# A change to a kernel

A Trainium2 kernel in raw Bass. Each change is traced through the code before it is run; then its result is given, and at the end why.

## The inputs

From the reference program:

~~~python
D_MODEL = 1024
BATCH = 1
SEQ = 512
DEPTH = 2
A_HEADS = 4
A_HEAD_DIM = 128
D_A = A_HEADS * A_HEAD_DIM
CHUNK = 128
B_GROUPS = 4
D_B = D_MODEL - D_A
B_CONV = 3
D_IN_AB = 2 * D_A + 3 * D_B
D_RNN = D_MODEL
LRU_HEADS = 8
LRU_HEAD_DIM = D_RNN // LRU_HEADS
C_CONV = 4
LRU_C = 8.0
N_GROUPS = 4
EXPERTS_PER_GROUP = 8
N_EXPERTS = N_GROUPS * EXPERTS_PER_GROUP
TOP_K = 2
D_EXPERT = 512
MOE_BLOCK = 128
N_EVEN = (DEPTH + 1) // 2
N_ODD = DEPTH // 2
EPS = 1e-6
CHUNK_2 = 64
Q_BLOCK = 128
NEG = -1e30
FOX_HEADS = 4
FOX_DIM = 64
DIFF_HEADS = 4
DIFF_QK = 64
DIFF_V = 2 * DIFF_QK
MLA_HEADS = 4
MLA_NOPE = 64
MLA_ROPE = 32
MLA_V = 64
MLA_Q_RANK = 256
MLA_KV_RANK = 128
ROPE_THETA = 10000.0
D_FF = 2816
CONV_W = 3
MIX_WIDTH = FOX_HEADS * FOX_DIM + DIFF_HEADS * DIFF_V + MLA_HEADS * MLA_V
IN_COLS = sum(IN_SIZES)
_drawn_inputs = setup_inputs
def setup_inputs(seed=0):
    out = dict(first_inputs(seed))
    for name, value in second_inputs(seed + 1).items():
        if name != "x":
            out[name + "_2"] = value
    return out
def setup_inputs(seed=0):
    import zlib
    import numpy as np
    out = dict(_drawn_inputs(seed))
    spreads = {}
    factors = {'c_b_a': 8.0,
     'c_b_x': 7.112,
     'moe_b_rg': 4.892,
     'diff_norm_g_2': 4.125,
     'q_norm_g_2': 8.0,
     'kv_norm_g_2': 8.0,
     'ln2_g_2': 3.183,
     'conv_b_2': 3.207}
    for name, (base, spread) in spreads.items():
        noise = np.random.default_rng([zlib.crc32(name.encode()), seed]).standard_normal(out[name].shape)
        drawn = base * np.exp(spread * noise) if base else spread * noise
        out[name] = __import__('jax').numpy.asarray(drawn.astype(out[name].dtype))
    for name, factor in factors.items():
        out[name] = (out[name] * factor).astype(out[name].dtype)
    return out
~~~

## The kernel

This version passes the check below. Parts that the changes do not touch are left out, as marked.

~~~python
import math
from contextlib import ExitStack
import numpy as np
import concourse.bass as bass
from concourse import mybir
F32 = mybir.dt.float32
F32R = mybir.dt.float32r
BF16 = mybir.dt.bfloat16
I32 = mybir.dt.int32
ALU = mybir.AluOpType
ACT = mybir.ActivationFunctionType
AX = mybir.AxisListType.X
P = 128
T = 512
NT = T // P
D = 1024
KD = D // P
NE = 32
CAP = 64
EPS = 1e-6
NEG = -1e30
UNIT = 2048
NRAW = 4
NSPLIT = 6
WORK_WORDS = 24576
EXTRA = (18432, 20480, 22528)
SLOTS = tuple(WORK_WORDS + UNIT * i for i in range(NRAW + NSPLIT)) + EXTRA
EXPERT_RINGS = ((12, 10, 11, 0, 1, 2, 3, 5, 6, 7, 8, 9, 4), (0, 1, 2, 3, 10, 11, 12, 5, 6, 7, 8, 9, 4))
NRING = len(SLOTS)
PAIRS = NE // 2
NOVER = T // CAP - 1
TAIL = 4
ALL_BANKS, SCORE_BANKS, OTHER_BANKS = tuple(range(8)), (0, 1, 2, 3), (4, 5, 6, 7)
TURN_BANKS, PIECE_BANK = (4, 5, 6), (7,)
BLOCKS = (3, 1, 2, 0)
PACK = [
    ("norm_mix_g", 16), ("b_conv_w", 12), ("a_ws_b", 4), ("c_conv_w", 32), ("c_conv_b", 8),
    ("c_b_a", 8), ("c_b_x", 8), ("c_lambda", 8), ("ln1_g_2", 16), ("ln2_g_2", 16), ("conv_w_2", 264),
    ("conv_b_2", 88), ("q_norm_g_2", 4), ("kv_norm_g_2", 2), ("norm_ffn_g", 16),
]
PCOL = {}
for _name, _n in PACK:
    PCOL[_name] = sum(n for _, n in PACK[:len(PCOL)])
NPACK = sum(n for _, n in PACK)
CONST = [
    ("ident", 128), ("tri", 128), ("trii", 128), ("ones", 128), ("fold", CAP), ("cos", 64),
    ("sin", 64), ("iota", CAP), ("iota32", 32), ("thr", NOVER), ("restart4", 16), ("restart8", 32),
    ("identb", 64), ("causalb", 64), ("blockb", 64), ("nearb", 256), ("far_q", 256), ("far_k", 192),
]
CCOL = {}
for _name, _n in CONST:
    CCOL[_name] = sum(n for _, n in CONST[:len(CCOL)])
NCONST = sum(n for _, n in CONST)
INS = [
    "x", "norm_ffn_g", "norm_final_g", "ab_w_in", "a_ln_g", "a_ws", "ab_w_out", "c_w_in", "c_w_a", "c_w_x", "c_w_out",
    "moe_b_rg", "moe_b_re", "moe_w_gate", "moe_w_up", "moe_w_down",
    "w_in_2", "fgate_b_2", "lam_q1_2", "lam_k1_2", "lam_q2_2", "lam_k2_2", "diff_norm_g_2", "w_uq_2", "w_ukv_2",
    "w_o_2", "w_up_2", "w_down_2", "final_g_2",
]
class Signal:
    def __init__(self, nc, name):
        self.h = nc.alloc_semaphore("s_" + name)
        self.n = self.base = 0
class Lane:
    def __init__(self, engine):
        self.e = engine
        self.passed = {}
        self.turn = {}
    def wait_ge(self, signal, k):
        self.wait_total(signal, signal.base + k)
    def wait_total(self, signal, n):
        if n > self.passed.get(signal, 0):
# ... lines 73 to 87 left out
        self.full, self.free = Signal(nc, name + "_full"), Signal(nc, name + "_free")
        self.banks = []
# ... lines 90 to 94 left out
class Banks:
    def __init__(self, nc, PE):
        self.t = [nc.alloc_psum_tensor(f"ps{i}", [P, 512], F32) for i in range(8)]
        self.owner = [None] * 8
        self.PE, self.among, self.last = PE, ALL_BANKS, {ALL_BANKS: 7}
    def take(self, kind, among=None):
        among = among or self.among
        i = self.last[among] = among[(among.index(self.last.get(among, among[-1])) + 1) % len(among)]
        if self.owner[i]:
            before, k = self.owner[i]
            self.PE.wait_total(before.free, k)
        kind.banks.append(self.t[i])
        self.owner[i] = (kind, len(kind.banks))
        return self.t[i]
    def skip(self, n):
        self.last[ALL_BANKS] = (self.last[ALL_BANKS] + n) % 8
class Rows:
    def __init__(self, XN, before, hi, lo, gain):
        self.XN, self.before, self.hi, self.lo, self.gain = XN, before, hi, lo, gain
        self.H = (lambda k: hi[:, k, :], lambda k: lo[:, k, :])
        self.done = {}
class Unit:
    def __init__(self, n, parts, split, first, slot, arrived, earlier):
        self.n, self.parts, self.split, self.first = n, parts, split, first
        self.slot, self.arrived, self.earlier = slot, arrived, earlier
        self.width = sum(k * cols for k, cols, _ in parts)
class Weights:
    def __init__(self, nc, SP, S, V, G, at):
        self.SP, self.S, self.V, self.G = SP, S, V, G
        half = UNIT // 2
        self.raw = [at(o, UNIT) for o in SLOTS]
        self.hi_ = [at(SLOTS[NRAW + i], half, dt=F32R) for i in range(NSPLIT)]
        self.lo_ = [at(SLOTS[NRAW + i] + half, half, dt=F32R) for i in range(NSPLIT)]
        self.s_raw = [nc.alloc_semaphore(f"s_raw{i}") for i in range(len(SLOTS))]
        self.count = [0] * len(SLOTS)
        self.holder = [None] * len(SLOTS)
        self.whi = Signal(nc, "whi")
        self.wlo = (Signal(nc, "wlo_dve"), Signal(nc, "wlo_pool"))
        self.consumed = Signal(nc, "w_consumed")
        self.units, self.of, self.halves, self.half_earlier = [], {}, [], []
        self.consumed_at, self.raw_consumed_at, self.vacated = {}, {}, {}
        self.n_loaded = self.n_dense = self.n_expert = self.limit = 0
# ... lines 137 to 143 stand in the diff
            self.n_expert += 1
        else:
            slot = self.n_dense % NRAW
            self.n_dense += 1
        self.count[slot] += 16 * sum(len(pieces) for _, _, pieces in parts)
        u = Unit(len(self.units), parts, split, len(self.halves), slot, self.count[slot], self.holder[slot])
        self.holder[slot] = u
        self.units.append(u)
        self.of.setdefault(key, []).append(u)
        if split:
# ... lines 154 to 160 stand in the diff
                self.holder[NRAW + s % NSPLIT] = s
    def start_expert_ring(self, vacated):
        self.n_expert = 0
        self.ring = EXPERT_RINGS[vacated]
        for slot in range(NRAW + NSPLIT, len(SLOTS)):
            self.holder[slot] = (vacated, slot)
    def start_dense_ring(self):
        self.n_dense = 0
        self.ring_start = len(self.halves)
    def wait_low(self, lane, s):
        engine, n = self.low[s]
        lane.wait_total(self.wlo[engine], n)
    def wait_until_left(self, lane, holder):
        if holder is None:
            return
        if isinstance(holder, int):
            lane.wait_total(*self.consumed_at[holder])
        elif isinstance(holder, tuple):
            for signal, n in self.vacated[holder]:
                lane.wait_total(signal, n)
        elif holder.split:
            self.wait_low(lane, holder.first)
            self.wait_low(lane, holder.first + 1)
        else:
            lane.wait_total(*self.raw_consumed_at[holder.n])
    def load_up_to(self, n):
        SP = self.SP
        while self.n_loaded < min(n, len(self.units)):
            u = self.units[self.n_loaded]
            self.wait_until_left(SP, u.earlier)
            at = 0
            for k, cols, pieces in u.parts:
                v = self.raw[u.slot][:, at:at + k * cols].rearrange("p (k n) -> p k n", k=k)
                for c0, w, src in pieces:
                    SP.e.dma_start(v[:, :, c0:c0 + w], src).then_inc(self.s_raw[u.slot], 16)
                at += k * cols
            self.n_loaded += 1
    def half(self, s):
        u, h = self.halves[s]
        w = u.width // 2
        return self.raw[u.slot][:, h * w:h * w + w], self.hi_[s % NSPLIT][:, 0:w], self.lo_[s % NSPLIT][:, 0:w], u
# ... lines 202 to 220 left out
    def steps(self, key):
        us = self.of[key]
        n = 2 * len(us)
        return [(u.first + h, u.parts[0][0] // 2, 2 * i + h == n - 1) for i, u in enumerate(us) for h in range(2)]
def build(nc, A, pack, const, out, cap=CAP):
    with ExitStack() as ctx:
        ctx.enter_context(nc.allow_non_contiguous_dma(reason="small rows"))
        program(nc, A, pack, const, out)
def program(nc, A, pack, const, out):
    pe, act, dve, pool, sp = nc.tensor, nc.scalar, nc.vector, nc.gpsimd, nc.sync
    PE, S, V, G, SP = (Lane(e) for e in (pe, act, dve, pool, sp))
    banks = Banks(nc, PE)
# ... lines 233 to 267 left out
    W = Weights(nc, SP, S, V, G, at)
# ... lines 269 to 281 left out
    SPLITS = NSPLIT
# ... lines 283 to 299 left out
    ba, bv, bf, bx = handoff("bank_act"), handoff("bank_dve"), handoff("bank_feat"), handoff("bank_x")
    idle = handoff("idle")
    def tensor_busy(n, left=None, right=None):
        bank = banks.take(idle)
# ... lines 304 to 326 left out
    def vector_norm(apply, groups, turn=None):
        for c0, n in groups:
            vector_roots(c0, n, turn and turn + c0)
            for c in range(c0, c0 + n):
# ... lines 331 to 340 left out
    def tensor_half(rows, half):
        rows.done[half] = []
        for j in range(KD // 2):
            bank = banks.take(bf)
# ... lines 345 to 394 left out
    def tensor_features(src, nk, kind, rows=P):
        for k in range(nk):
            bank = banks.take(kind(k))
# ... lines 398 to 408 left out
            up(bf.free, dve.tensor_tensor(lo, bank[:, :], f32(hi), ALU.subtract))
        else:
            up(bf.free, dve.scalar_tensor_tensor(lo, bank[:, :], gain, f32(hi), ALU.mult, ALU.subtract))
    def tensor_first_product(rows, key, n, width, kind, feature=False):
        bs = {}
        def matmul(o, t, w, k, a, first, stop):
            at_ = o if feature else t
            if at_ not in bs:
                bs[at_] = banks.take(kind)
            if feature:
                return pe.matmul(bs[o][:, t], w[:, P * o:P * o + P], a(k)[:, t], start=first, stop=stop)
            return pe.matmul(bs[t][:, 0:width], a(k)[:, P * t:P * t + P], w, start=first, stop=stop)
        if not rows.done:
            tensor_half(rows, 0)
        steps = W.steps(key)
        for half in range(2):
            if feature:
                parts = [(o, slice(2 * P * half, 2 * P * half + 2 * P)) for o in range(n)]
            else:
                parts = [(0, 2 * half), (0, 2 * half + 1)]
            k = 0
            for s, nk, end in steps:
                hi, lo = (x.rearrange("p (k n) -> p k n", k=nk) for x in W.need(s, PE))
                for j in range(nk):
                    PE.wait_total(bf.free, rows.done[half][k // 2])
                    for o, t in parts:
                        for pi, (w, a) in enumerate(((hi, rows.H[0]), (hi, rows.H[1]), (lo, rows.H[0]))):
                            i = matmul(o, t, w[:, j, :], k, a, k == 0 and pi == 0, k == KD - 1 and pi == 2)
                        if k == KD - 1 and (half or not feature):
                            W.consumed_at[s] = (kind.full, up(kind.full, i))
                    if half == 0 and k == 3:
                        tensor_half(rows, 1)
                    k += 1
                if half and not end:
# ... lines 443 to 454 stand in the diff
        def bank_of(o):
            if o not in bs:
                bs[o] = banks.take(kind)
            return bs[o]
        k0 = 0
        steps = W.steps(key)
        for i, (s, nk, end) in enumerate(steps[:len(steps) - tail]):
            if between and s % 2 == 0:
                between(i // 2)
            hi, lo = (x.rearrange("p (k n) -> p k n", k=nk) for x in W.need(s, PE))
            for k in range(nk):
                if ready:
                    ready(k0 + k + 1)
                last = end and k == nk - 1
                for o in outs:
                    bank = bank_of(o)
                    for pi, (wp, ap) in enumerate(((hi, a[0]), (hi, a[1]), (lo, a[0]))):
                        first = i == 0 and k == 0 and pi == 0
                        stop = last and pi == 2
                        if feature:
                            ins = pe.matmul(bank[:, :], wp[:, k, P * o:P * o + P], ap(k0 + k), start=first, stop=stop)
                        else:
                            ins = pe.matmul(bank[:, 0:width], ap(k0 + k)[:, P * o:P * o + P], wp[:, k, :],
                                            start=first, stop=stop)
                    if last:
                        W.consumed_at[s] = (kind.full, up(kind.full, ins))
            if not end:
                W.consumed_at[s] = (W.consumed, up(W.consumed, ins))
            k0 += nk
        if tail:
            rows = []
            for s, nk, _ in steps[len(steps) - tail:]:
                hi, lo = (x.rearrange("p (k n) -> p k n", k=nk) for x in W.need(s, PE))
                rows += [(hi[:, k, :], lo[:, k, :], k0 + k) for k in range(nk)]
# ... lines 489 to 505 left out
    def scalar_product(key, evacuate=None, tail=0, second=None):
# ... lines 507 to 514 left out
    def vector_product(key, evacuate=None, tail=0, second=None):
# ... lines 516 to 523 left out
    def gpsimd_product(key, tail=0):
# ... lines 525 to 530 left out
    def sync_stage(key, ahead=NRAW):
# ... lines 532 to 546 left out
    def tensor_out(key, a, ready, between=None, ahead=None, amid=None):
# ... lines 548 to 559 left out
    def vector_out(key, apply, ahead, second=None):
        vector_product((key, 0), vector_add_to_x(0), second=second)
# ... lines 562 to 582 left out
    def scalar_last_product(key, tail, ahead=None):
# ... lines 584 to 591 left out
    def vector_last_product(key, tail, apply, ahead=None):
# ... lines 593 to 622 left out
    def sync_start():
        for c in range(NT):
            if c == 2:
                W.load_up_to(1)
            sp.dma_start(X[:, c, :], A["x"][0, P * c:P * c + P]).then_inc(s_x[c], 16)
# ... lines 628 to 650 left out
    def plan_ab():
        for s in (2, 3, 4, 1, 0):
            plan_cols(("ab", s), A["ab_w_in"][0], 512 * s, 512)
        plan_out("abo", A["ab_w_out"][0], order=(1, 0))
    def mixer_ab():
# ... lines 656 to 668 left out
        smalls = [(fgB[:, :, :], A["fgate_b_2"].partition_broadcast(P)),
                  (dnB[:, :, :], A["diff_norm_g_2"].partition_broadcast(P)),
                  (rbB[:, :, 0:4], A["moe_b_rg"].partition_broadcast(P)),
                  (rbB[:, :, 4:36], A["moe_b_re"].partition_broadcast(P))]
        def tensor():
# ... lines 674 to 676 left out
            tensor_product(("ab", 4), ALL4, 512, H, bv, feature=True)
            PE.wait_ge(ws_masked, 4)
            bank = banks.take(ba)
# ... lines 680 to 686 left out
            for h in range(4):
                bank = banks.take(bv)
                up(bv.full, pe.matmul(bank[:, :].rearrange("p (a b) -> p a b", a=4), WT[:, h, :],
                                      VV[:, :, P * h:P * h + P], start=True, stop=True))
            def transposes(ui):
                if ui == 1:
                    PE.wait_ge(bv.free, 8)
# ... lines 694 to 702 left out
        def scalar():
# ... lines 704 to 715 left out
            act.dma_start(WS[:, :, :], A["a_ws"][0].rearrange("h t s -> t h s")).then_inc(s_ws, 16)
            act.dma_start(lnB, A["a_ln_g"][0].partition_broadcast(P)).then_inc(s_ws, 16)
# ... lines 718 to 746 left out
            S.wait_ge(bv.free, 8)
# ... lines 748 to 751 left out
        def vector():
# ... lines 753 to 763 left out
            def gates():
                for m in range(4):
                    bank = bv.next(V)
                    V.wait_ge(ba.free, 8)
                    up(bv.free, dve.tensor_tensor(GC[:, m, :], bank[:, :], GC[:, m, :], ALU.mult))
            vector_product(("ab", 4), gates)
            V.wait_total(bv.free, bv.free.n)
# ... lines 771 to 793 left out
            for h in range(4):
                bank = bv.next(V)
                up(bv.free, dve.scalar_tensor_tensor(
# ... lines 797 to 820 left out
        W.vacated[0, 10] = [(bf.full, bf.full.base + KD + 4)]
        W.vacated[0, 11] = [(bv.full, bv.full.base + 8)]
        W.vacated[0, 12] = []
# ... lines 824 to 828 left out
    def plan_lru():
        w = A["c_w_in"][0]
        for s in range(2):
            plan_cols(("xr", s), w, 1024 + 512 * s, 512)
        for s in range(2):
            W.add("gates", [(4, 128, A[name][0][4 * s:4 * s + 4].rearrange("h i j -> i h j")) for name in ("c_w_a", "c_w_x")],
                  split=False)
            plan_cols(("gt", s), w, 512 * s, 512)
        plan_out("lruo", A["c_w_out"][0])
    def mixer_rglru(rows, late, last_square, last_norm):
# ... lines 839 to 851 left out
        def tensor():
            tensor_first_product(rows, ("xr", 0), 4, 512, ba, True)
            tensor_product(("xr", 1), ALL4, 512, H, ba, feature=True)
            for s in range(2):
                gates = W.of["gates"][s]
                wg = W.need_raw(gates, PE)[:, 0:1024].rearrange("p (g h j) -> p g h j", g=2, h=4)
                for h in HEADS[s]:
                    PE.wait_ge(x_conv, h + 1)
                    for g in range(2):
                        bank = banks.take(ba)
# ... lines 862 to 998 left out
        W.vacated[1, 10] = [(ylo, ylo.base + 4)]
        W.vacated[1, 11] = W.vacated[1, 12] = [(bx.full, bx.full.base + 8)]
# ... lines 1001 to 1009 left out
    def plan_moe(layer):
        wg, wu, wd = A["moe_w_gate"][layer], A["moe_w_up"][layer], A["moe_w_down"][layer]
        for p in range(PAIRS):
            for kind, w, kd, n in (("g", wg, KD, 512), ("u", wu, KD, 512), ("d", wd, 4, 1024)):
                for u in range(2):
                    for e in (2 * p, 2 * p + 1):
                        src = w[e].rearrange("(p k) n -> p k n", k=kd)[:, kd // 2 * u:kd // 2 * (u + 1), :]
                        W.add((kind, layer, p), [(kd // 2, n, src)], split=False, expert=True)
# ... lines 1018 to 1020 left out
    def load_moe(layer):
        act.dma_start(WR[:, :, :], A["router"][layer]).then_inc(s_wr[layer], 16)
        act.dma_start(GK[:, layer, :], A["norm_ffn_g"][layer].rearrange("(p k) -> p k", k=KD)).then_inc(s_wr[layer], 16)
# ... lines 1024 to 1032 left out
    def tensor_turn_rows(layer, kind, c, k0, nk):
        x_added(PE, layer, c, k0 // (KD // 2))
        bank = banks.take(kind)
# ... lines 1036 to 1045 left out
    def vector_turned(layer, c, k0, nk):
        bank = bv.next(V)
        up(bv.free, dve.tensor_copy(turned_to(layer, c, k0, nk), bank[:, 0:P * nk].rearrange("p (k t) -> p k t", k=nk)))
# ... lines 1049 to 1061 left out
    def tensor_turns_ahead(layer):
        mark["x", layer] = len(bx.banks) - 2 * NT + 1
        for c, kind in ((0, ba), (1, bv)):
            for k0 in (0, 4):
                tensor_turn_rows(layer, kind, c, k0, 4)
        for c, kind in ((2, ba), (3, bv)):
# ... lines 1068 to 1116 left out
    def moe(layer, last_square, last_norm, next_half, next_norm):
# ... lines 1118 to 1166 left out
        def tensor_fold(chunks):
            bank = banks.take(bv)
            for c in chunks:
                i = pe.matmul(bank[:, 36 * c:36 * c + 36], LT[:, P * c:P * c + P], cst("fold")[:, 0:36], start=True, stop=True)
            up(bv.full, i)
        def tensor_route():
            early, middle, last = banks.take(blt), banks.take(blt), banks.take(blt_last)
            tensor_router(layer, early, (0, 1), range(KD // 2))
            for k0 in (4, 6):
                tensor_turn_rows(layer, bv, 3, k0, 2)
# ... lines 1177 to 1187 left out
            bank = banks.take(bv)
# ... lines 1189 to 1194 left out
            up(bv.full, i)
        def tensor_first_gather():
            PE.wait_ge(pick_r, 2)
            PE.wait_total(hb, NT * (layer + 1))
            four = [(banks.take(ch), ch) for u in range(2) for ch in (bga, bgv)]
# ... lines 1200 to 1211 left out
        def tensor_gather(q, u):
            PE.wait_ge(pick_r, 2 * q + 2)
            for j, ch in enumerate((bga, bgv)):
                bank = banks.take(ch)
# ... lines 1216 to 1222 left out
        def tensor_slots(p):
            PE.wait_ge(gate3, 1)
            PE.wait_ge(pick, p + 1)
            bank = banks.take(bslot)
# ... lines 1227 to 1233 left out
        def tensor_expand(kind, ch, p):
            bank = banks.take(ch)
# ... lines 1236 to 1245 left out
        def tensor_hidden(p):
            PE.wait_ge(bu.free, p + 1)
            bank = banks.take(bhid)
# ... lines 1249 to 1251 left out
        def tensor_contract(p):
            PE.wait_ge(bhid.free, p + 1)
            two = [banks.take(bdown) for _ in range(2)]
            for u in range(2):
                us = W.of["d", layer, p][2 * u:2 * u + 2]
                w = [W.need_raw(x, PE)[:, :].rearrange("p (k n) -> p k n", k=2) for x in us]
                for n in range(2):
                    for k in range(2):
                        for e in range(2):
                            ins = pe.matmul(two[n][64 * e:64 * e + 64, :], HDT[:, 2 * u + k, 64 * e:64 * e + 64],
# ... lines 1262 to 1268 left out
        def tensor_combine(p, c, halves=(0, 1)):
# ... lines 1270 to 1272 left out
            for n in halves:
                bank = banks.take(bx)
# ... lines 1275 to 1374 left out
        def vector_route():
# ... lines 1376 to 1379 left out
            def logits(chunks):
                bank = bv.next(V)
# ... lines 1382 to 1384 left out
                return up(bv.free, ins)
            logits((0, 1))
            V.wait_total(bv.free, logits((2, 3)))
# ... lines 1388 to 1400 left out
            bank = bv.next(V)
# ... lines 1402 to 1425 left out
            V.wait_total(bv.free, up(bv.free, dve.tensor_copy(CNT, bank[:, 128:160])))
# ... lines 1427 to 1531 left out
        wg, wu, wd = A["moe_w_gate"][layer], A["moe_w_up"][layer], A["moe_w_down"][layer]
        with nc.If(nblocks > 0):
            with nc.Fori(0, nblocks):
# ... lines 1535 to 1551 left out
                def fetch(wsrc, kk):
                    sp.wait_ge(s_loop, n[0])
                    order = "e (k p) n -> p (e k) n" if kk == 4 else "e (p k) n -> p (e k) n"
                    src = wsrc[bass.ds(e, 1)].rearrange(order, p=P)
# ... lines 1556 to 1617 left out
                        i = pe.matmul(banks.t[2 * (c % 2) + m][:, :], STO[0:CAP, P * c:P * c + P],
                                      YO[0:CAP, 512 * m:512 * m + 512], start=True, stop=True)
                    step(i)
                    dve.wait_ge(s_loop, n[0])
                    for m in range(2):
                        x = X[:, c, 512 * m:512 * m + 512]
                        vs_(dve.tensor_tensor(x, banks.t[2 * (c % 2) + m][:, :], x, ALU.add))
                    act.wait_ge(s_loop, n[0])
                    step(act.activation(junk[:, :], X[:, c, :], ACT.Square, accum_out=SM[:, c:c + 1]))
                    act.wait_ge(s_loop, n[0])
                    step(act.activation(SM[:, c:c + 1], SM[:, c:c + 1], ACT.Sqrt, bias=ONE[:, 2:3], scale=1.0 / D))
                    act.wait_ge(s_loop, n[0])
                    if next_norm:
                        dve.wait_ge(s_loop, n[0])
                        vs_(dve.reciprocal(SM[:, c:c + 1], SM[:, c:c + 1]))
                        vs_(dve.tensor_scalar(XN_[1][:, c, :], X[:, c, :], SM[:, c:c + 1], None, ALU.mult))
                dve.wait_ge(s_loop, n[0])
                vs_(dve.tensor_scalar(BC, BC, 1.0, None, ALU.add))
                nc.all_engine_barrier(sems_to_clear=range(s_loop.num, s_loop.num + 2))
        if not next_norm:
            return late
        return late, lambda: scalar_squares(whole, (2, 3)), lambda: vector_norm(next_norm, ((2, 1), (3, 1)))
    bsc, bpt, bo, bpc = handoff("scores"), handoff("turned"), handoff("values"), handoff("pieces")
    lam_in, lam_out, nlam, ckv, q1k1, mx, rc, share, mixed, o_done, cum, cum_parts = (
        sig(n) for n in ("lam_in", "lam_out", "nlam", "ckv", "q1k1", "max", "recip", "share", "mixed", "o_done", "cum", "cum_parts"))
    OUT_ORDER = (1, 0)
    ROWS_OUT = [4 * u + k for u in OUT_ORDER for k in range(4)]
    FEATURES_OUT = (6, 7, 4, 5, 2, 3, 0, 1)
    def plan_att(i):
        w = A["w_in_2"][i]
        for u in range(2):
            r = w[512 * u:512 * u + 512].rearrange("(k p) n -> p k n", p=P)
            W.add(("mla", i), [(4, 420, ((0, 416, r[:, :, 2308:2724]), (416, 4, r[:, :, 768:772])))])
        plan_cols(("dq", i), w, 772, 512)
        W.add(("up", i), [(2, 384, A["w_uq_2"][i].rearrange("(k p) n -> p k n", p=P)),
# ... lines 1653 to 1659 stand in the diff
            return at(o - 12288 if rows.hi is HT_[1][0] and 12288 <= o < 20480 else o, *dims, dt=dt)
        O = at_(8192, 4, 1024)
        PBT = at_(12288, 4, 512)
        PB = [PBT[:, j, :] for j in range(4)]
        PTT = at_(14336, 4, 512)
        PTB = [PTT[:, j, :] for j in range(4)]
        VM = O[:, :, 0:256]
        Q1 = O[:, :, 256:640]
        K1 = O[:, :, 640:1024].rearrange("p c (h n) -> p c h n", h=4)
        CTT = at_(12288, 3, 512)
        ROT = at_(13824, 2, 4, 4, 16)
        KR = at_(14336, 4, 32)
        QT = at_(16384, 4, 512)
        KT = at_(18432, 4, 512)
        DQ = at_(20480, 4, 512)
        CM = at_(22528, 4, 384)
        DK = at_(22528, 4, 512)
        DV = at_(16384, 4, 512)
        SQ = at_(18944, 16, 128, dt=BF16)
        FQK = at_(20480, 4, 512)
        FV = at_(22528, 4, 256)
        CM6 = at_(15360, 2, 4, P, dt=BF16)
        LM = at_(24448, 2, 64)
        LQ = at_(19456, 4, 64)
        LF = sb_cum[:, 0:16].rearrange("p (c h) -> p c h", c=4)
        CU = sb_cum[:, 16:32].rearrange("p (c h) -> p c h", c=4)
        z = [sb_cum[:, 32 + 16 * j:48 + 16 * j] for j in range(3)]
        of_q, of_k = (CM6[:, j, :, :].rearrange("p c (h a b) -> p c h a b", h=4, b=2) for j in range(2))
        turned_q, turned_k = junk[:, 0:T], junk[:, T:2 * T]
        near_diff, far_q, far_k = (cst_bf16(name) for name in ("nearb", "far_q", "far_k"))
        lam_init = 0.8 - 0.6 * math.exp(-0.3 * i)
        up_unit = W.of[("up", i)][0]
        cos, sin = cst("cos").rearrange("p (c n) -> p c n", c=4), cst("sin").rearrange("p (c n) -> p c n", c=4)
        def ckv_gain(k):
            return col("q_norm_g_2", 2 * i + k) if k < 2 else col("kv_norm_g_2", i)
        mla_jobs = [(qc, "mla", h, QT[0:96, h, P * qc:P * qc + P], KT[0:96, h, :],
# ... lines 1696 to 1699 left out
        fox_jobs = [(qc, "fox", h, FQK[64 * (h % 2):64 * (h % 2) + 64, h // 2, P * qc:P * qc + P],
                     FQK[64 * (h % 2):64 * (h % 2) + 64, 2 + h // 2, :],
                     lambda j, h=h: FV[:, j, 64 * h:64 * h + 64], 64)
                    for two in range(2) for qc in BLOCKS for h in (2 * two, 2 * two + 1)]
        M_DIFF, M_FOX = len(mla_jobs), len(mla_jobs) + len(diff_jobs)
# ... lines 1705 to 1709 left out
        def turned_jobs(m, two):
            return [(m + k, job) for k, job in enumerate(two) if job[1] != "diff1"]
        jobs = mla_jobs + diff_jobs + fox_jobs
        N_STEPS = len(jobs) // 2
        DIFF_STEP, FOX_STEP = M_DIFF // 2, M_FOX // 2
        DV_STEP, FV_STEP = DIFF_STEP + 2, FOX_STEP + 3
        def pipeline(engine, at_step, steps):
            for p in steps:
                if p in at_step:
                    at_step[p]()
                for lag, part in engine:
                    for m in range(max(0, 2 * (p - 5)), min(2 * p + 2, len(jobs)), 2):
                        if m // 2 + (lag(m) if callable(lag) else lag) == p:
                            part(m, jobs[m:m + 2])
        def with_features(at_step, o_feature):
            for n in range(3):
                at_step[FOX_STEP + 5 + n] = lambda n=n: o_feature(FEATURES_OUT[2 * n:2 * n + 2])
            return at_step
        def rest_of_steps(engine):
            pipeline(engine, {}, range(N_STEPS, N_STEPS + 4))
        def tensor_scores(m, two):
            taken = [banks.take(bsc, SCORE_BANKS) for _ in two]
            for bank, (qc, _, _, q, k, _, _) in zip(taken, two):
                n = P * (qc + 1)
                pe.matmul(bank[:, 0:n], q, k[:, 0:n], start=True, stop=False)
            for bank, (qc, kind, h, _, _, _, _) in zip(taken, two):
                n = P * (qc + 1)
                if kind == "fox":
                    rows_ = slice(32 * h, 32 * h + 6)
                    pe.matmul(bank[:, 0:n], turned_q[rows_, P * qc:P * qc + P], turned_k[rows_, 0:n], start=False, stop=False)
                elif kind != "mla" and qc:
                    rows_ = slice(64 * int(kind[-1]), 64 * int(kind[-1]) + 3)
                    pe.matmul(bank[:, 0:n - P], far_q[rows_, P * h:P * h + P], far_k[rows_, T - n:T - P], start=False, stop=False)
            for bank, (qc, kind, h, _, _, _, _) in zip(taken, two):
                n = P * (qc + 1)
                near = {"mla": cst_bf16("blockb"), "fox": cst_bf16("causalb")}.get(kind, near_diff[:, P * h:P * h + P])
                up(bsc.full, pe.matmul(bank[:, n - P:n], cst_bf16("identb"), near, start=False, stop=True))
        def tensor_turn(m, two):
            for m, job in turned_jobs(m, two):
                if job[1] == "diff0":
                    PE.wait_ge(mixed, (m - M_DIFF) // 2 + 1)
                else:
                    PE.wait_ge(bsc.free, m + 1)
                bank = banks.take(bpt)
                for j in range(job[0] + 1):
# ... lines 1755 to 1760 stand in the diff
                bank = banks.take(bo)
                for j in range(qc + 1):
                    ins = pe.matmul(bank[:, 0:dv], PTB[n % 4][:, P * j:P * j + P], vals(j), start=(j == 0), stop=(j == qc))
                up(bo.full, ins)
        def tensor_pieces(key):
            steps = W.steps(key)
            def piece(o, ks, bank):
                for k in ks:
                    s, nk, _ = steps[k // (KD // len(steps))]
                    hi, lo = (x.rearrange("p (k n) -> p k n", k=nk)[:, k % nk, P * o:P * o + P] for x in W.need(s, PE))
                    for pi, (wp, ap) in enumerate(((hi, H[0]), (hi, H[1]), (lo, H[0]))):
                        ins = pe.matmul(bank[:, :], wp, ap(k), start=(k == 0 and pi == 0), stop=(k == KD - 1 and pi == 2))
                return (bpc.full, up(bpc.full, ins)) if ks[-1] == KD - 1 else None
            return piece
        def consume(key, done):
            for s, _, _ in W.steps(key):
                W.consumed_at[s] = done
        def tensor_o_features(ks):
            tensor_features(lambda c, j: O[:, c, P * ks[j]:P * ks[j] + P], len(ks), lambda k: bf)
        def tensor_o_feature(ks):
            PE.wait_ge(o_done, 4 * NT)
            tensor_o_features(ks)
        def tensor():
            tensor_first_product(rows, ("mla", i), 1, 420, ba)
# ... lines 1785 to 1790 stand in the diff
            PE.wait_ge(ba.free, 4 + 4 + 2)
            PE.wait_ge(bv.free, 1)
            for c in range(NT):
                bank = banks.take(ba)
                for k in range(2):
                    ins = pe.matmul(bank[:, 0:384], CTT[:, k, P * c:P * c + P], wq[:, k, :], start=(k == 0), stop=(k == 1))
                up(ba.full, ins)
                bank = banks.take(ba)
                n = up(ba.full, pe.matmul(bank[:, :], CTT[:, 2, P * c:P * c + P], raw[:, 768:1280], start=True, stop=True))
            W.raw_consumed_at[up_unit.n] = (ba.full, n)
            PE.wait_ge(cum, 1)
            bank = banks.take(bv)
            for c in range(NT):
                for j in range(c + 1):
# ... lines 1805 to 1818 stand in the diff
                bank = banks.take(ba)
                for j in range(2):
                    for c in range(NT):
                        ins = pe.transpose(bank[:, :].bitcast(BF16)[:, T * j + P * c:T * j + P * c + P], CM6[:, j, c, :],
                                           cst_bf16("identb"))
                up(ba.full, ins)
            def piece_rows(piece, o, ks, among=PIECE_BANK):
                if ks[0] == 0:
                    open_piece[o] = banks.take(bpc, among)
# ... lines 1828 to 1834 stand in the diff
                elif DIFF_STEP + 4 <= p < FOX_STEP:
                    n = p - DIFF_STEP - 4
                    if n % 3 < 2:
                        k = n // 3 * 2 + n % 3
                        piece_rows(queries[0], 0, range(k, k + 1))
                elif p == FOX_STEP:
                    piece_rows(queries[0], 1, range(4, KD))
                elif p in (FOX_STEP + 1, FOX_STEP + 2):
                    half = p - FOX_STEP - 1
                    done = piece_rows(queries[0], 3, range(4 * half, 4 * half + 4))
                    if half:
                        consume(("fqk", i), done)
            queries = []
            engine = (0, tensor_scores), (2, tensor_turn), (0, tensor_between), (3, tensor_values)
            def values_of_diff():
                banks.among = OTHER_BANKS
# ... lines 1851 to 1857 stand in the diff
                PE.wait_ge(bpc.free, 6)
# ... lines 1859 to 1866 stand in the diff
                                            FV_STEP: values_of_fox,
                                            FOX_STEP + 4: lambda: PE.wait_ge(bpc.free, 8)}, tensor_o_feature), range(N_STEPS))
            def rest(unit):
                if unit == 1:
                    banks.among = OTHER_BANKS
                    rest_of_steps(engine)
                    PE.wait_ge(bo.free, N_TURNS)
                    tensor_o_features(FEATURES_OUT[6:])
                    banks.among = ALL_BANKS
            def ready(n):
                PE.wait_total(bf.free, mark["o"] + 1 + max(FEATURES_OUT.index(k) for k in ROWS_OUT[:n]))
            banks.among = SCORE_BANKS
            tensor_out(("atto", i), [lambda k, f=f: f(ROWS_OUT[k]) for f in H], ready, rest,
                       ahead=lambda: tensor_half(next_rows, 0))
        def scalar_scores(m, two):
            for m, job in zip((m, m + 1), two):
                n = P * (job[0] + 1)
                bank = bsc.next(S)
                if m > 3:
                    S.wait_ge(bpt.full, turn_of(m - 4) + 1)
                S.wait_ge(mx, m + 1)
                up(bsc.free, act.activation(PB[m % 4][:, 0:n], bank[:, 0:n], ACT.Exp, bias=AT[:, m % 8:m % 8 + 1],
                                            accum_out=AT[:, 8 + m % 8:9 + m % 8]))
        def scalar_turn(m, two):
            for m, job in turned_jobs(m, two):
                n = P * (job[0] + 1)
                bank = bpt.next(S)
                turn = turn_of(m)
                if turn > 3:
                    S.wait_ge(bo.full, turn - 3)
                up(bpt.free, act.activation(PTB[turn % 4][:, 0:n], bank[:, 0:n], ACT.Copy))
        def squares_lag(m):
            return 3 if m == M_FOX - 2 else 4 if m >= M_FOX - 8 else 5
        def scalar_squares_of_values(m, two):
            qc, kind, h = two[0][:3]
            if kind == "diff0":
# ... lines 1903 to 1905 left out
        def scalar_piece(dst, o, scale=1.0):
            bank = bpc.next(S)
            up(bpc.free, act.activation(dst[:, o, :], bank[:, :], ACT.Copy, scale=scale))
# ... lines 1909 to 1911 left out
        def scalar():
            scalar_rows(rows, last_square, late, ahead)
            for j, nm in enumerate(("lam_q1_2", "lam_k1_2", "lam_q2_2", "lam_k2_2")):
                act.dma_start(LQ[:, j, :], A[nm][i].partition_broadcast(P)).then_inc(s_lq[i], 16)
# ... lines 1916 to 1921 left out
            scalar_product(("mla", i), cm_evacuate)
# ... lines 1923 to 1952 left out
            engine = (2, scalar_turn), (0, scalar_scores), (squares_lag, scalar_squares_of_values)
            behind_dk, behind_fqk = late_halves(("dk", i), 4), late_halves(("fqk", i), 4)
# ... lines 1955 to 1974 left out
            pipeline(engine, with_features({1: sums_turned, 4: lambda: scalar_piece(DK, 2), DIFF_STEP: end_of_dk,
                                            DIFF_STEP + 1: lambda: W.hi(behind_dk[1]), DV_STEP: values_of_diff,
                                            FOX_STEP: queries_of_fox, FOX_STEP + 1: lambda: scalar_piece(FQK, 1, 0.125),
                                            FV_STEP: values_of_fox}, scalar_o_features), range(N_STEPS))
            def rest():
                rest_of_steps(engine)
                scalar_o_features(FEATURES_OUT[6:])
            scalar_product((("atto", i), 0), second=rest)
            S.wait_total(bf.free, mark["o"] + 8)
            sqrt_table()
            return scalar_last_product((("atto", i), 1), TAIL, lambda: scalar_half(next_rows, 0))
        def vector_scores(m, two):
            for m, job in zip((m, m + 1), two):
# ... lines 1988 to 1990 left out
        def vector_reciprocals(m, two):
# ... lines 1992 to 1994 left out
        def vector_share(m, two):
            if two[0][1] == "diff0":
# ... lines 1997 to 2001 left out
        def vector_mixture(m, two):
            if two[0][1] == "diff0":
                V.wait_ge(share, (m - M_DIFF) // 2 + 1)
                n = P * (two[0][0] + 1)
# ... lines 2006 to 2011 left out
        def vector_values(m, two):
            for m, (qc, kind, h, _, _, _, dv) in turned_jobs(m, two):
                bank = bo.next(V)
                V.wait_ge(rc, m // 2 + 1)
                c0 = 256 + P * h if kind == "diff0" else (768 if kind == "mla" else 0) + 64 * h
                up(bo.free, dve.tensor_scalar(O[:, qc, c0:c0 + dv], bank[:, 0:dv], AT[:, 16 + m % 8:17 + m % 8], None, ALU.mult))
# ... lines 2018 to 2020 left out
        def vector():
            vector_rows(rows, last_norm, late, ahead)
            vector_product(("mla", i))
# ... lines 2024 to 2042 left out
            bank = bv.next(V)
            up(bv.free, dve.tensor_scalar(CTT[:, 1, :], bank[:, :], ckv_gain(1), None, ALU.mult))
# ... lines 2045 to 2060 left out
            bank = bv.next(V)
            V.wait_total(bv.free, up(bv.free, dve.tensor_copy(sb_cum[:, 16:32], bank[:, 0:16])))
# ... lines 2063 to 2075 left out
            for T_ in (QT, KT):
                for h in (1, 3):
                    bank = bv.next(V)
                    up(bv.free, dve.tensor_scalar(T_[0:96, h, :], bank[0:96, :], 96 ** -0.5 if T_ is QT else 1.0, None, ALU.mult))
            V.wait_ge(ba.free, 10 + 8 + 4)
            engine = (2, vector_mixture), (0, vector_scores), (sums_lag, vector_reciprocals), (values_lag, vector_values), (1, vector_share)
# ... lines 2082 to 2088 left out
            behind_dk, behind_fqk = late_halves(("dk", i), 4), late_halves(("fqk", i), 4)
# ... lines 2090 to 2100 left out
            pipeline(engine, with_features({DIFF_STEP: lambda: W.lo(behind_dk[0], V), DIFF_STEP + 1: lambda: W.lo(behind_dk[1], V),
                                            DV_STEP: values_of_diff, FV_STEP: values_of_fox}, vector_o_features), range(N_STEPS))
            def rest():
                rest_of_steps(engine)
                vector_o_features(FEATURES_OUT[6:])
            return vector_out(("atto", i), norm_of_rows(next_rows), lambda: vector_half(next_rows, 0), rest)
        def gpsimd():
            gpsimd_late(late)
            for key in (("mla", i), ("dq", i), ("dk", i), ("dv", i), ("fqk", i), ("fv", i)):
                gpsimd_product(key)
            for n in range(2):
                gpsimd_product((("atto", i), n), TAIL * n)
# ... lines 2113 to 2115 left out
        sync_stage((("atto", i), 1))
        return late_halves((("atto", i), 1), TAIL), *left
# ... lines 2118 to 2127 left out
    def plan_ffn(i):
        w, wd = A["w_up_2"][i], A["w_down_2"][i]
        for m0, groups in FFN_PARTS:
            m = m0
            for n in groups:
                plan_cols(("fg", i, m), w, P * m, P * n)
                plan_cols(("fu", i, m), w, 2816 + P * m, P * n)
# ... lines 2135 to 2247 left out
    def load_final():
        loaded["final"] = at(22528, 1024)[:, :]
        act.dma_start(loaded["final"], A["final_g_2"].partition_broadcast(P)).then_inc(s_final, 16)
# ... lines 2251 to 2258 left out
    def plan_middle():
        W.add("fn", [(1, D, A["norm_final_g"].partition_broadcast(P).unsqueeze(1))], split=False)
# ... lines 2261 to 2298 left out
    W.limit = end_ab
    left = mixer_ab()
    end_of_stage()
    W.limit = end_lru
# ... lines 2303 to 2307 left out
    W.limit = len(W.halves)
# ... lines 2309 to 2314 left out
        before, rows = rows, rows_at(XN_[0], 1 - i, lambda k, i=i: col("ln2_g_2", 8 * i + k))
        left = attention(i, before, *left, rows)
        end_of_stage()
        before, rows = rows, None if i else rows_at(XN_[1], 1, lambda k: col("ln1_g_2", 8 + k))
# ... lines 2319 to 2353 left out
    key = np.arange(T - P)
# ... lines 2355 to 2377 left out
~~~

## The check

Each version is built for the chip and then run in the instruction-level simulator with its race detector on. The run must end, and the outputs must be finite and agree with the reference within bounds. A version can fail by a data race, a semaphore race, a deadlock, NaN or inf, wrong values, a read of memory that it has not written, or a refusal by the build. The simulator fills memory that was never written with NaN and refuses most reads of bytes that still belong to an earlier tile.

## Change 1, to the kernel above

~~~diff
--- before.py
+++ after.py
@@ -137,7 +137,7 @@
         self.ring = EXPERT_RINGS[0]
         self.ring_start = -NSPLIT
         self.low, self.n_low = [], [0, 0]
-    def add(self, key, parts, split=True, expert=False):
+    def add(self, key, parts, split=True, expert=False, pool=False):
         parts = [(k, cols, src if isinstance(src, tuple) else ((0, cols, src),)) for k, cols, src in parts]
         if expert:
             slot = self.ring[self.n_expert % NRING]
@@ -154,7 +154,7 @@
             for h in range(2):
                 s = len(self.halves)
                 self.halves.append((u, h))
-                engine = int(s % 2 == 1 or s < self.ring_start + NSPLIT)
+                engine = int(pool or s % 2 == 1 or s < self.ring_start + NSPLIT)
                 self.n_low[engine] += 1
                 self.low.append((engine, self.n_low[engine]))
                 self.half_earlier.append(self.holder[NRAW + s % NSPLIT])
@@ -443,12 +443,12 @@
                     W.consumed_at[s] = (W.consumed, up(W.consumed, i))
         if feature:
             banks.skip(n)
-    def plan_cols(key, w, c0, n, order=(0, 1)):
+    def plan_cols(key, w, c0, n, order=(0, 1), pool=False):
         for u in order:
-            W.add(key, [(4, n, w[512 * u:512 * u + 512, c0:c0 + n].rearrange("(k p) n -> p k n", p=P))])
-    def plan_out(key, w, order=(0, 1)):
+            W.add(key, [(4, n, w[512 * u:512 * u + 512, c0:c0 + n].rearrange("(k p) n -> p k n", p=P))], pool=pool)
+    def plan_out(key, w, order=(0, 1), pool=False):
         for n in range(2):
-            plan_cols((key, n), w, 512 * n, 512, order)
+            plan_cols((key, n), w, 512 * n, 512, order, pool=pool and n == 0)
     def tensor_product(key, outs, width, a, kind, ready=None, feature=False, between=None, tail=0, ahead=None,
                        amid=None):
         bs = {}
@@ -1653,7 +1653,7 @@
                           (1, 512, A["w_ukv_2"][i].rearrange("(k p) n -> p k n", p=P))], split=False)
         for key, c0, n in (("dk", 1284, 512), ("dv", 1796, 512), ("fqk", 0, 512), ("fv", 512, 256)):
             plan_cols((key, i), w, c0, n)
-        plan_out(("atto", i), A["w_o_2"][i], OUT_ORDER)
+        plan_out(("atto", i), A["w_o_2"][i], OUT_ORDER, pool=True)
     def attention(i, rows, late, last_square, last_norm, next_rows):
         H, (HTH, HTL), ahead = rows.H, (rows.hi, rows.lo), i > 0
         def at_(o, *dims, dt=F32):
@@ -1755,6 +1755,8 @@
                     ins = pe.transpose(bank[:, P * j:P * j + P], PB[m % 4][:, P * j:P * j + P], ident)
                 up(bpt.full, ins)
         def tensor_values(m, two):
+            if two[0][1] != "mla":
+                PE.wait_ge(ba.free, 10 + 8 + 4 + 1 + (4 if two[0][1] == "diff0" else 8))
             for m, (qc, _, _, _, _, vals, dv) in turned_jobs(m, two):
                 n = turn_of(m)
                 PE.wait_ge(bpt.free, n + 1)
@@ -1785,6 +1787,8 @@
             tensor_product(("dq", i), ALL4, 512, H, ba, feature=True)
             PE.wait_ge(ckv, 8)
             tensor_features(lambda c, k: CM[:, c, P * k:P * k + P], 3, lambda k: bv if k % 2 else ba)
+            piece, first_keys = tensor_pieces(("dk", i)), banks.take(bpc)
+            piece(0, range(KD // 2), first_keys)
             PE.wait_dma(W.s_raw[up_unit.slot], up_unit.arrived)
             raw = W.raw[up_unit.slot]
             wq = raw[:, 0:768].rearrange("p (k n) -> p k n", k=2)
@@ -1805,14 +1809,11 @@
                     ins = pe.matmul(bank[:, 4 * c:4 * c + 4], cst("trii") if j == c else cst("ones"), LF[:, j, :],
                                     start=(j == 0), stop=(j == c))
             up(bv.full, ins)
-            piece = tensor_pieces(("dk", i))
-            for o in (0, 1):
-                piece(o, range(KD), banks.take(bpc))
+            piece(0, range(KD // 2, KD), first_keys)
+            piece(1, range(KD), banks.take(bpc))
             PE.wait_ge(q1k1, 1)
             tensor_features(lambda c, h: Q1[:, c, 96 * h:96 * h + 96], 4, lambda k: bv if k % 2 else ba, rows=96)
             tensor_features(lambda c, h: K1[:, c, h, :], 4, lambda k: bv if k % 2 else ba, rows=96)
-            PE.wait_ge(ba.free, 10 + 8 + 4)
-            PE.wait_ge(bv.free, 2 + 4)
             open_piece = {}
             def sums_turned():
                 PE.wait_ge(cum_parts, 1)
@@ -1828,7 +1829,7 @@
                 return piece(o, ks, open_piece[o])
             def tensor_between(m, two):
                 p = m // 2
-                if p < DIFF_STEP:
+                if p < DIFF_STEP and p:
                     done = piece_rows(piece, 2 + p // 4, range(2 * (p % 4), 2 * (p % 4) + 2))
                     if p == DIFF_STEP - 1:
                         consume(("dk", i), done)
@@ -1851,7 +1852,6 @@
                 tensor_product(("dv", i), ALL4, 512, H, ba)
                 banks.among = TURN_BANKS
                 queries.append(tensor_pieces(("fqk", i)))
-                PE.wait_ge(ba.free, 10 + 8 + 4 + 1 + 4)
             def queries_of_fox():
                 piece_rows(queries[0], 2, range(KD), TURN_BANKS)
                 piece_rows(queries[0], 1, range(KD // 2))
@@ -1859,8 +1859,10 @@
             def values_of_fox():
                 banks.among = OTHER_BANKS
                 tensor_product(("fv", i), ALL4, 256, H, ba)
-                PE.wait_ge(ba.free, 10 + 8 + 4 + 1 + 4 + 4)
             PE.wait_ge(bpc.free, 2)
+            piece_rows(piece, 2, range(2))
+            PE.wait_ge(ba.free, 10 + 8 + 4)
+            PE.wait_ge(bv.free, 2 + 4)
             banks.among = TURN_BANKS
             mark["o"] = len(bf.banks)
             pipeline(engine, with_features({1: sums_turned, DV_STEP: values_of_diff, FOX_STEP: queries_of_fox,
~~~

### Trace

1. The diff by hunk.
 - `add` gains `pool=False`. It feeds only `engine = int(pool or ...)`, so it decides which of `wlo_dve` and `wlo_pool` counts a low half.
 - `plan_cols` and `plan_out` pass `pool` through; `plan_out` applies it for `n == 0` only.
 - `plan_out(("atto", i), ..., pool=True)`: the four low halves of `("atto", i), 0` go to engine 1.
 - `tensor_values`: a new wait on `ba.free` for jobs that are not "mla", with 23 + 4 or 23 + 8.
 - Attention `tensor()`: `first_keys = banks.take(bpc)` and half of piece 0 (k = 0..3) move ahead of the up-projection loop. The other half (k = 4..7) stays after the `cum` matmuls, followed by piece 1.
 - The waits `ba.free >= 22` and `bv.free >= 6` leave their place after the K1 features.
 - `tensor_between` skips p = 0. Its two k of piece 2 are issued by `piece_rows(piece, 2, range(2))` before the pipeline, with the two removed waits after it.
 - The `ba.free` waits at the ends of `values_of_diff` and `values_of_fox` are removed.

2. Low halves on the pool. For unit halves s and s+1, `self.low.append((engine, self.n_low[engine]))` gives both engine 1 with consecutive counts. `wait_low` reads the same tuple, so a consumer waits on the matching signal. `gpsimd_product((("atto", i), n), TAIL * n)` already runs for n = 0. Whether the vector and pool routines choose their halves from `W.low` is in lines left out (202 to 220), so nothing is concluded from them.

3. Legality of the split accumulation. `piece(0, range(4), first_keys)` issues `start=(k == 0 and pi == 0)` at k = 0 and `stop` only at k = 7. `ks[-1]` is 3, so `if ks[-1] == KD - 1` returns None and `bpc.full` is not raised. Later `piece(0, range(4, 8), first_keys)` continues without `start`; the has_written bits remain set if no other group starts in that bank, so the sum would continue properly. This needs the bank `first_keys` to stay untouched meanwhile. Does it?

4. Bank rotation between the two halves. `take` computes `among[(among.index(self.last...) + 1) % len(among)]`, one step round the ring per call. `banks.among` at the start is `ALL_BANKS` as `Banks.__init__` sets it; attention itself restores `ALL_BANKS` in `rest`. Call the bank of `first_keys` b. In `take`, `kind.banks.append` makes `len(bpc.banks)` 1 in layer 0, so `self.owner[b] = (bpc, 1)`.
 Then the loop `for c in range(NT)` runs with two takes of `ba` per trip:
 - c = 0: banks b+1 and b+2.
 - c = 1: b+3 and b+4.
 - c = 2: b+5 and b+6.
 - c = 3: the first take is b+7, the second is b+8, which modulo 8 is b.
 The eighth take therefore falls on the bank that holds the half-made piece 0. Between `first_keys` and this take the printed text has only `piece(0, range(KD // 2), first_keys)`, which takes no bank, `PE.wait_dma`, two `wait_ge`, and the loop; no line there alters `banks.among`. If `among` were a smaller ring, the return to b would come even sooner.

5. What that take does. `self.owner[b]` is `(bpc, 1)`, so `self.PE.wait_total(before.free, k)` is `PE.wait_total(bpc.free, 1)`. The guard is `n > self.passed.get(signal, 0)`; in layer 0 no earlier wait on `bpc.free` exists on this lane (the first printed one is `PE.wait_ge(bpc.free, 2)`, further down), so 1 > 0 and the wait is issued.

6. Who raises `bpc.free` to 1? The printed incrementer is `scalar_piece`: `bank = bpc.next(S)` and then `up(bpc.free, act.activation(...))`. Any vector counterpart lies in lines left out, but it too must take a bank that the tensor engine has declared full. `bpc.full` is raised in `tensor_pieces` only: `(bpc.full, up(bpc.full, ins)) if ks[-1] == KD - 1 else None`. The first such call is `piece(0, range(KD // 2, KD), first_keys)`. It stands on the same tensor queue, after the loop, after `PE.wait_ge(cum, 1)`, and after the `cum` matmuls. The tensor engine, stopped at the c = 3 wait, never reaches it. The Trainium skill's PSUM page states that MATMULs start and complete in program order, and only LDWEIGHTS may be pulled ahead, so the later matmuls cannot overtake.

7. Could the evacuation be released without `bpc.full`? `next` is in lines left out (90 to 94), yet the hand-off has a `full` and a `free` signal, and a reader that did not wait on `full` would read an unfinished bank in the earlier version as well. The loop of waits is thus: PE waits `bpc.free >= 1`; the evacuator waits `bpc.full >= 1`; PE raises that only after its own wait. Nothing else breaks the ring.

8. Why the old order did not meet this: there piece 0 took its bank after the loop and the `bv` take, and issued all eight k at once, so `bpc.full` was raised before the rotation could come back.

9. The early need of `dk` halves. `W.need` for k = 0..3 uses steps 0 and 1 of four (8 // 4 = 2 k per step). Their split slots are six halves back, at the third and fourth halves of `mla` (4 mla + 4 dq halves precede dk), already consumed by the first product. When the scalar and vector engines write those halves depends on lines left out, so a second possible cycle there is left open.

10. The moved `ba.free` waits. For "diff0" the new wait is 10 + 8 + 4 + 1 + 4 = 27, the same number as the removed one; for fox, 31, also equal. `tensor_values` runs at lag 3, at step DIFF_STEP + 3 for the first diff pair, after `DV_STEP` = DIFF_STEP + 2 has issued the values product. The fox pair at lag 3 runs at FV_STEP itself, and `pipeline` calls `at_step[p]()` before the engine parts. Both waits come before the reads of DV and FV. `fox` gets 8 by the else branch and "diff1" never leads a pair. These hold.

11. Piece 2 at p = 0. `piece_rows(piece, 2, range(2))` has `ks[0] == 0`, so it takes bank 7 from `PIECE_BANK`; p = 1..3 add k = 2..7 and `2 + p // 4` is 2. Each k is issued once. The bank is preceded by `PE.wait_ge(bpc.free, 2)`, and `take` waits for its last owner. The removed waits for 22 and 6 stand before `pipeline`, thus before the first score reads QT and KT. This closes.

12. Weighing. The rotation fault is fixed at build time by counting eight takes, is independent of timing and comes in the first attention layer, before any output could be wrong. The low-half change and the moved waits show no fault in the printed lines. The forecast is a tensor engine that stops at the eighth `ba` take on `bpc.free >= 1`, with the other engines stopping behind it: a deadlock.

Verdict before the run: it deadlocks (chance of passing: 4 in 100).

### Result

The version deadlocked.

~~~text
DeadlockException: Deadlock detected!
simulate(): machine quiescent with 35 timeline(s) still parked — deadlock:
  core 0 I-11561: parked on SemWait { wait: SyncWait { sync_type: semaphore, id: 210, ant_name: Some("s_pieces_free"), wait_mode: sem_ge_imm, wait_value: Some(1), wait_reg: None }, receive_overhead_ns: 29 }
  core 0 I-12991: parked on SemWait { wait: SyncWait { sync_type: semaphore, id: 142, ant_name: Some("s_bank_act_full"), wait_mode: sem_ge_imm, wait_value: Some(75), wait_reg: None }, receive_overhead_ns: 8 }
  core 0 I-13636: parked on SemWait { wait: SyncWait { sync_type: semaphore, id: 143, ant_name: Some("s_bank_act_free"), wait_mode: sem_ge_imm, wait_value: Some(75), wait_reg: None }, receive_overhead_ns: 7 }
[cut]
~~~

## Trying a fix

Step 4 found it, with steps 5 and 6: the park on `s_pieces_free` at 1 is the eighth `ba` take returning to `first_keys`. Only that return needs a skip; `banks.skip(-1)` after the features restores the phase. The message is cut after three parks.

~~~diff
--- before.py
+++ after.py
@@ -1800,4 +1800,6 @@
                     ins = pe.matmul(bank[:, 0:384], CTT[:, k, P * c:P * c + P], wq[:, k, :], start=(k == 0), stop=(k == 1))
                 up(ba.full, ins)
+                if c == NT - 1:
+                    banks.skip(1)
                 bank = banks.take(ba)
                 n = up(ba.full, pe.matmul(bank[:, :], CTT[:, 2, P * c:P * c + P], raw[:, 768:1280], start=True, stop=True))
@@ -1815,4 +1817,5 @@
             tensor_features(lambda c, h: Q1[:, c, 96 * h:96 * h + 96], 4, lambda k: bv if k % 2 else ba, rows=96)
             tensor_features(lambda c, h: K1[:, c, h, :], 4, lambda k: bv if k % 2 else ba, rows=96)
+            banks.skip(-1)
             open_piece = {}
             def sums_turned():
~~~

With `first_keys` in bank b, the eighth take lands on b+1 and waits for the loop's first `ba` bank. The ring next meets b at the fifth of the eight Q1 and K1 features, after piece 0 is complete; before the change that was the seventh. A left-out evacuation order that puts piece 0 behind the fifth feature would deadlock, though that is unlikely. The low halves on the pool remain a second risk, in left-out lines. Chance of passing: 77 in 100.

The patched version passed the check.

The run confirms that the eighth `ba` take was the fault and that keeping it off the open bank cures it; the patched version was not run on a chip. The change stays whole. The price is that the eighth take waits for the evacuation of the loop's first `ba` bank. The guess that the left-out evacuation order suits the earlier return to b held. No run left out `banks.skip(-1)` while keeping `banks.skip(1)`, so its need is unproven.

## Why change 1 failed

The rule comes from the code: a wait cannot be met when the increment that it depends on, here `bpc.full` by way of the evacuator's `bpc.free`, is queued behind it on the same engine. Before the change, every bank that piece 0 took was closed before the next take. The debugging page of the Trainium skill lists unsatisfiable semaphore waits among the causes of hangs, so a chip would hang too; not run.

The trace in hindsight. The forecast was right, and steps 4 to 6 decided it. The message bears out step 5's claim that the wait is issued, and the deadlock settles step 7's doubt about an early release. Step 2 rested on left-out lines about low halves and step 9 on left-out scalar and vector code; both left the matter open. Step 7 reasoned about the left-out `next`, and step 10's claim that "diff1" never leads a pair rested on the unprinted `diff_jobs`. The patched version keeps these parts of the change unaltered and passes the simulator, so no second fault showed there.

To carry over. When an accumulation is split so that its bank stays open across other work, count the bank takes between the halves around the ring in use. If a take returns to the open bank, check whether the matmul whose increment lets the evacuator free it is queued behind that take's wait.
